# A change to a kernel

A Trainium2 kernel in Tile. Each change is traced through the code before it is run; then its result is given, and at the end why.

## The inputs

From the reference program:

~~~python
D_MODEL = 1024
BATCH = 1
SEQ = 512
DEPTH = 2
N_MIXERS = 2
N_A = (DEPTH + 1) // 2
N_B = DEPTH // 2
MLA_HEADS = 16
MLA_Q_RANK = 512
MLA_KV_RANK = 256
MLA_NOPE = 64
MLA_ROPE = 32
MLA_V = 64
MLA_IN = MLA_Q_RANK + MLA_KV_RANK + MLA_ROPE
DSA_HEADS = 16
DSA_KV_HEADS = 4
DSA_GROUP = DSA_HEADS // DSA_KV_HEADS
DSA_HEAD_DIM = 64
IDX_HEADS = 8
IDX_DIM = 64
TOPK_MAX = 256
DSA_IN = (DSA_HEADS * DSA_HEAD_DIM + 2 * DSA_KV_HEADS * DSA_HEAD_DIM
          + IDX_HEADS * IDX_DIM + IDX_DIM + IDX_HEADS)
MEM_LEN = 256
XA_HEADS = 4
XA_HEAD_DIM = D_MODEL // XA_HEADS
FFN_HIDDEN = -(-8 * D_MODEL // (3 * 256)) * 256
REL_BUCKETS = 32
REL_MAX_DIST = 128
Q_BLOCK = 128
ROPE_BASE = 10000.0
LN_EPS = 1e-5
RMS_EPS = 1e-6
ALPHA = (2 * DEPTH) ** 0.25
BETA = (8 * DEPTH) ** -0.25
kernel_name = "hybrid_mla_dsa_deepnorm_block"
gather_rows = jax.vmap(lambda table, idx: table[idx])
_drawn_inputs = setup_inputs
def setup_inputs(seed: int = 0) -> dict:
    key = jax.random.key(seed)
    ks = jax.random.split(key, 24)
    f32 = jnp.float32
    def w(k, shape, fan_in, scale=1.0):
        return jax.random.normal(k, shape, f32) * (fan_in ** -0.5) * scale
    x = jax.random.normal(ks[0], (BATCH, SEQ, D_MODEL), f32)
    mem = jax.random.normal(ks[1], (BATCH, MEM_LEN, D_MODEL), f32)
    offset = jax.random.randint(ks[2], (BATCH, 1), 0, 1024, dtype=jnp.int32)
    positions = (offset + jnp.arange(SEQ, dtype=jnp.int32)[None, :]).astype(jnp.int32)
    rel_bias = jax.random.normal(ks[3], (REL_BUCKETS, DSA_HEADS), f32) * 0.5
    return {
        "x": x,
        "mem": mem,
        "positions": positions,
        "rel_bias": rel_bias,
        "mla_w_in": w(ks[4], (N_A, D_MODEL, MLA_IN), D_MODEL),
        "mla_q_norm": 1.0 + 0.01 * jax.random.normal(ks[5], (N_A, MLA_Q_RANK), f32),
        "mla_w_uq": w(ks[6], (N_A, MLA_Q_RANK, MLA_HEADS * (MLA_NOPE + MLA_ROPE)), MLA_Q_RANK),
        "mla_kv_norm": 1.0 + 0.01 * jax.random.normal(ks[7], (N_A, MLA_KV_RANK), f32),
        "mla_w_ukv": w(ks[8], (N_A, MLA_KV_RANK, MLA_HEADS * (MLA_NOPE + MLA_V)), MLA_KV_RANK),
        "mla_w_o": w(ks[9], (N_A, MLA_HEADS * MLA_V, D_MODEL), MLA_HEADS * MLA_V, BETA),
        "dsa_w_in": w(ks[10], (N_B, D_MODEL, DSA_IN), D_MODEL),
        "dsa_w_o": w(ks[11], (N_B, DSA_HEADS * DSA_HEAD_DIM, D_MODEL), DSA_HEADS * DSA_HEAD_DIM, BETA),
        "xa_w_q": w(ks[12], (DEPTH, D_MODEL, D_MODEL), D_MODEL),
        "xa_w_kv": w(ks[13], (DEPTH, D_MODEL, 2 * D_MODEL), D_MODEL),
        "xa_w_o": w(ks[14], (DEPTH, D_MODEL, D_MODEL), D_MODEL, BETA),
        "ffn_w_in": w(ks[15], (DEPTH, D_MODEL, 2 * FFN_HIDDEN), D_MODEL),
        "ffn_w_down": w(ks[16], (DEPTH, FFN_HIDDEN, D_MODEL), FFN_HIDDEN, BETA),
        "ln_g": 1.0 + 0.01 * jax.random.normal(ks[17], (DEPTH, 3, D_MODEL), f32),
        "ln_b": 0.01 * jax.random.normal(ks[18], (DEPTH, 3, D_MODEL), f32),
    }
def setup_inputs(seed=0):
    import zlib
    import numpy as np
    out = dict(_drawn_inputs(seed))
    spreads = {}
    factors = {'mla_q_norm': 8.0, 'mla_kv_norm': 8.0}
    for name, (base, spread) in spreads.items():
        noise = np.random.default_rng([zlib.crc32(name.encode()), seed]).standard_normal(out[name].shape)
        drawn = base * np.exp(spread * noise) if base else spread * noise
        out[name] = __import__('jax').numpy.asarray(drawn.astype(out[name].dtype))
    for name, factor in factors.items():
        out[name] = (out[name] * factor).astype(out[name].dtype)
    return out
~~~

## The kernel

This version passes the check below. Parts that the changes do not touch are left out, as marked.

~~~python
import math
from contextlib import ExitStack
import numpy as np
import concourse.bass as bass
import concourse.tile as tile
from concourse import mybir
from concourse.masks import make_identity
from concourse._compat import with_exitstack
F32 = mybir.dt.float32
FR = mybir.dt.float32r
I32 = mybir.dt.int32
AF = mybir.ActivationFunctionType
ALU = mybir.AluOpType
AX = mybir.AxisListType
PSUM = bass.MemoryType.PSUM
DRAM = bass.MemoryType.DRAM
P = 128
S = 512
D = 1024
NT = S // P
NK = D // P
MEM = 256
FFN = 2816
NJ = FFN // P
FFN_GROUPS = ((0, 2), (2, 6), (6, 10), (10, 14), (14, 18), (18, 22))
NG = len(FFN_GROUPS) - 2
F0 = FFN_GROUPS[0][1] * P
FS = FFN_GROUPS[-1][0] * P
ALPHA = 4.0 ** 0.25
LN_EPS = 1e-5
RMS_EPS = 1e-6
BIG = 2.0 ** 100
TOPK = 128
GW = 640
WARM = 9
NV = 256 + 8 + 64
NC0 = 256 + 32 + 16
INV_FREQ = [1.0, 0.5623413324356079, 0.3162277638912201, 0.17782793939113617,
# ... lines 39 to 41 left out
BUCKET_LO = [0, 1, 2, 3, 4, 5, 6, 7, 8, 9, 10, 11, 12, 13, 14, 15, 16, 19, 21, 24, 27, 31, 35, 40,
# ... lines 43 to 60 left out
def tile_hybrid_mla_dsa_deepnorm_block(ctx: ExitStack, tc: tile.TileContext, A: dict, out: bass.AP):
    nc = tc.nc
    cp = ctx.enter_context(tc.tile_pool(name="cp", bufs=1))
    wp = ctx.enter_context(tc.tile_pool(name="wp", bufs=5))
    tp = ctx.enter_context(tc.tile_pool(name="tp", bufs=2))
    pp = ctx.enter_context(tc.tile_pool(name="pp", bufs=4, space=PSUM))
    dp = ctx.enter_context(tc.tile_pool(name="dp", bufs=1, space=DRAM))
    uid = [0]
    def nm(s):
        uid[0] += 1
        return f"{s}_{uid[0]}"
    def t2(dt=F32, shape=(P, 512)):
        return tp.tile(list(shape), dt, tag="t2", name=nm("t2"), bufs=39)
    def t8(dt=FR, shape=(P, 4, 512)):
        return tp.tile(list(shape), dt, tag="t8", name=nm("t8"), bufs=9)
    def small(n=1):
        return tp.tile([P, n], F32, tag="sm", name=nm("sm"), bufs=32)
    def bank(tag, shape=(P, 512)):
        return pp.tile(list(shape), F32, tag=tag, name=nm("ps"))
    def behind(ins):
        return tc.issue_after(ins.ins) if ins else ExitStack()
    high, low, load, power, scaled = ([None] for _ in range(5))
    def split(h, l, src, eng=None, after=None, copy_after=None):
        with behind(copy_after):
            high[0] = nc.scalar.copy(h, src)
        with behind(after):
            low[0] = (eng or nc.vector).tensor_tensor(l, src, h.bitcast(F32), op=ALU.subtract)
    def split_pe(h, l, ps):
        first = nc.scalar.copy(h, ps)
        nc.tensor.matmul(ps, identn, h, start=False, stop=True, skip_group_check=True)
        nc.scalar.copy(l, ps)
        return first
    def chunk(src, shape, eng=None, after=(None, None), copy_after=None):
        n = int(np.prod(shape[1:]))
        raw = wp.tile([P, 1024], F32, tag="raw", name=nm("raw"), bufs=3)
        with behind(after[0]):
            load[0] = nc.sync.dma_start(raw[:, :n], src)
        h = wp.tile([P, 1024], FR, tag="wh", name=nm("wh"))
        l = wp.tile([P, 1024], FR, tag="wl", name=nm("wl"))
        split(h[:, :n], l[:, :n], raw[:, :n], eng, after[1], copy_after)
        if len(shape) == 2:
            return h[:, :n], l[:, :n]
        k = shape[1]
        return (h[:, :n].rearrange("p (k m) -> p k m", k=k), l[:, :n].rearrange("p (k m) -> p k m", k=k))
    def chunk_ahead(src, k):
        n = src.shape[-1]
        raw = wp.tile([P, 1024], F32, tag="raw", name=nm("raw"), bufs=3)
        nc.sync.dma_start(raw[:, :n], src)
        t = t8(FR, (P, 2, 1024))
        h, l = t[:, 0, :n], t[:, 1, :n]
        split(h, l, raw[:, :n])
        return [x.rearrange("p (k m) -> p k m", k=k) for x in (h, l)]
    def mm3(ps, st, mv, start, stop, more=False):
        nc.tensor.matmul(ps, st[0], mv[0], start=start, stop=False, skip_group_check=more)
        nc.tensor.matmul(ps, st[0], mv[1], start=False, stop=False, skip_group_check=more)
        return nc.tensor.matmul(ps, st[1], mv[0], start=False, stop=stop, skip_group_check=more)
    ident = cp.tile([P, P], F32, name="ident")
    make_identity(nc, ident)
    warm = pp.tile([P, 512], F32, tag="b", name="warm")
    for _ in range(WARM):
        nc.tensor.matmul(warm[:, 0:P], ident, ident, start=True, stop=True)
    identn = cp.tile([P, P], FR, name="identn")
    nc.vector.tensor_scalar(identn, ident, -1.0, None, op0=ALU.mult)
    identb = cp.tile([P, P], FR, name="identb")
# ... lines 125 to 127 left out
    nc.gpsimd.affine_select(out=mask[:, 384:512], in_=mask[:, 384:512], pattern=[[-1, 128]],
                            compare_op=ALU.is_ge, fill=-BIG, base=0, channel_multiplier=1)
    cst = cp.tile([P, 8], F32, name="cst")
    mhalf = cp.tile([P, 1], F32, name="mhalf")
    nc.gpsimd.memset(mhalf, -0.5)
    four = cp.tile([P, 1], F32, name="four")
    nc.gpsimd.memset(four, 4.0)
    X = [None, None]
    def x_of(tt):
        return X[tt // 2][:, tt % 2]
    def load_x(src):
        for i in range(2):
            X[i] = t8(F32, (P, 2, D))
            nc.sync.dma_start(X[i], src[2 * P * i:2 * P * i + 2 * P, :].rearrange("(t p) d -> p t d", p=P))
    xsp = dp.tile([S, D], F32, name="xsp")
    scr = dp.tile([5, 16, P, GW], F32, name="scr")
    vscr = dp.tile([16, GW], F32, name="vscr")
    flag = cp.tile([1, 1], I32, name="flag")
    ones = cp.tile([P, 1], F32, name="ones")
    nc.gpsimd.memset(ones, 1.0)
    def hi_lo(src, rows, cols):
        res = []
        for op, arg in ((ALU.arith_shift_right, 16), (ALU.bitwise_and, 0xFFFF)):
            i_ = t2(I32)
            f_ = t2()
            nc.vector.tensor_scalar(i_[:rows, :cols], src, arg, None, op0=op)
            nc.vector.tensor_copy(f_[:rows, :cols], i_[:rows, :cols])
            res.append(f_)
        return res
    raw_x = [t8(F32) for _ in range(2)]
    def threes(tag, dt, bufs=5):
        ts = [wp.tile([P, 1024], dt, tag=tag, name=nm(tag), bufs=bufs) for _ in range(3)]
        return [t[:, 0:3 * NC0].rearrange("p (k m) -> p k m", k=3) for t in ts]
# ... lines 161 to 170 left out
    nc.sync.dma_start(raw_x[1][:, 2:4], xr[3])
    posi = t2(I32)
    nc.sync.dma_start(posi, A["positions"].broadcast_to((P, S)))
    nc.sync.dma_start(cst, A["consts"])
    NR, NC = 73, 7
    def general_bias():
        yield
        pn = t2(I32)
        for i in range(2):
            nc.sync.dma_start(pn[:NR, NC * i:NC * i + NC], A["positions"][0, i:i + NR * NC].rearrange("(p c) -> p c", c=NC))
        fh, fl = hi_lo(pn[:NR, :2 * NC], NR, 2 * NC)
        dd = t2()
        for f_, o in ((fh, 0), (fl, NC)):
            nc.vector.tensor_tensor(dd[:NR, o:o + NC], f_[:NR, NC:2 * NC], f_[:NR, 0:NC], op=ALU.subtract)
        nc.vector.scalar_tensor_tensor(dd[:NR, 0:NC], dd[:NR, 0:NC], 65536.0, dd[:NR, NC:2 * NC], op0=ALU.mult, op1=ALU.add)
        nc.vector.tensor_scalar(dd[:NR, 0:NC], dd[:NR, 0:NC], 1.0, None, op0=ALU.not_equal)
        fm = small()
        nc.vector.tensor_reduce(fm[:NR], dd[:NR, 0:NC], axis=AX.X, op=ALU.max)
        yield
        pf = bank("a")
        nc.tensor.matmul(pf[0:1, 0:1], fm[:NR], ones[:NR], start=True, stop=True)
        fc = small()
        nc.vector.tensor_scalar(fc[0:1], pf[0:1, 0:1], 0.5, None, op0=ALU.is_gt)
        nc.vector.tensor_copy(flag, fc[0:1])
        yield
        g = nc.gpsimd
        r = nc.values_load(flag[0:1, 0:1], engines=(mybir.EngineType.Pool,), min_val=0, max_val=1)
        with tc.If(r != 0):
            pk_, pq_ = t2(I32), t2(I32)
            g.dma_start(pk_, A["positions"].broadcast_to((P, S)))
            for qt in range(NT):
                g.dma_start(pq_[:, qt:qt + 1], A["positions"][0, P * qt:P * qt + P].rearrange("(p c) -> p c", c=1))
            rel = t2()
            g.dma_start(rel, A["rel_bias"].rearrange("(o b) h -> o (b h)", o=1).broadcast_to((P, 512)))
            kh, kl, qh, ql = t2(), t2(), t2(), t2()
            for src, n, h_, l_ in ((pk_, S, kh, kl), (pq_, NT, qh, ql)):
# ... lines 207 to 210 left out
            ge = [t2(F32, (P, P)), t2(F32, (P, P))]
            acc = [t2(F32, (P, 4, P)) for _ in range(4)]
            tmp = t2(F32, (P, 4, P))
            relv = rel.rearrange("p (b h) -> p b h", b=32)
            for qt in range(NT):
                c0 = 127 + 384 - 128 * qt
                for kb in range(qt + 1):
                    ks = slice(P * kb, P * kb + P)
                    g.tensor_scalar(d, kh[:, ks], -1.0, qh[:, qt:qt + 1], op0=ALU.mult, op1=ALU.add)
                    g.tensor_scalar(e, kl[:, ks], -1.0, ql[:, qt:qt + 1], op0=ALU.mult, op1=ALU.add)
                    g.tensor_scalar(d, d, 65536.0, None, op0=ALU.mult)
                    g.tensor_tensor(d, d, e, op=ALU.add)
                    g.memset(ge[0], 1.0)
                    for b in range(32):
                        now, nxt = ge[b % 2], ge[(b + 1) % 2]
                        if b < 31:
                            g.tensor_scalar(nxt, d, float(BUCKET_LO[b + 1]), None, op0=ALU.is_ge)
                            g.tensor_tensor(now, now, nxt, op=ALU.subtract)
                        for c in range(4):
                            dst = acc[c] if b == 0 else tmp
                            g.tensor_tensor(dst, now.unsqueeze(1).broadcast_to((P, 4, P)),
                                            relv[:, b, 4 * c:4 * c + 4].unsqueeze(2).broadcast_to((P, 4, P)), op=ALU.mult)
                            if b:
                                g.tensor_tensor(acc[c], acc[c], tmp, op=ALU.add)
                    for c in range(4):
                        if kb == qt:
                            g.affine_select(out=acc[c], in_=acc[c], pattern=[[0, 4], [-1, P]], compare_op=ALU.is_ge,
                                            fill=-BIG, base=0, channel_multiplier=1)
                        g.dma_start(scr[1 + qt, 4 * c:4 * c + 4, :, c0 + P * kb:c0 + P * kb + P].rearrange("h p k -> p h k"),
                                    acc[c])
        yield
    def bias_table():
        relb = t2()
        nc.sync.dma_start(relb[0:32, 0:16], A["rel_bias"])
        oh = t2()
        nc.sync.dma_start(oh[0:32], A["onehot"][:, 0:S])
        yield
        pb = bank("a")
        nc.tensor.matmul(pb[0:16], relb[0:32, 0:16], oh[0:32], start=True, stop=True)
        vb, vn = t2(), t2(F32, (P, GW - S))
        nc.scalar.mul(vb[0:16], pb[0:16], 8.0)
        nc.sync.dma_start(vscr[:, 0:S], vb[0:16])
        nc.gpsimd.memset(vn[0:16], -BIG)
        nc.sync.dma_start(vscr[:, S:GW], vn[0:16])
        yield
    def bias_rows(h):
        dst = scr[0, h]
        nc.sync.dma_start(bass.AP(tensor=dst.tensor, offset=dst.offset, ap=[[GW + 1, P], [1, GW - 1]]),
                          vscr[h:h + 1, 0:GW - 1].broadcast_to((P, GW - 1)))
    def rstd_of(var, scale, eps):
        a = small()
        nc.vector.tensor_scalar(a, var, scale, eps, op0=ALU.mult, op1=ALU.add)
        b = small()
        power[0] = nc.gpsimd.tensor_tensor(b, a, mhalf, op=ALU.pow)
        return b
    def k_of(tiles, k):
        h, l = tiles[k // 4]
        return h[:, k % 4], l[:, k % 4]
    def load_ln(i, j):
        gb = t8(F32, (P, 2, D))
        nc.sync.dma_start(gb[:, 0], A["ln_g"][i, j:j + 1].broadcast_to((P, D)))
        nc.sync.dma_start(gb[:, 1], A["ln_b"][i, j:j + 1].broadcast_to((P, D)))
        return gb
    LASTS = ((0, 512), (512, 1024))
    TAIL = ((0, 256), (256, 512))
    class Norm:
        def __init__(self, gb, last=False, spill=False):
            self.gb, self.last, self.spill = gb, last, spill
            self.stats = {}
            self.XT = None if last else [(t8(), t8()) for _ in range(2)]
        def stat(self, tt, n, c0=0, c1=512):
            if tt not in self.stats:
                self.stats[tt] = small(24)
                self.ns = {**getattr(self, "ns", {}), tt: 0}
            i = self.ns[tt]
            self.ns[tt] += 1
            nc.vector.bn_stats(self.stats[tt][:, 6 * i:6 * i + 6], x_of(tt)[:, 512 * n + c0:512 * n + c1])
        def finish(self, tt):
            self.affine(tt)
            self.turn(tt)
        def affine(self, tt):
            mv = small(2)
            nc.vector.bn_aggr(mv, self.stats[tt][:, 0:6 * self.ns[tt]].rearrange("p (a b) -> p a b", b=6))
            rs = rstd_of(mv[:, 1:2], 1.0, LN_EPS)
            if self.last:
# ... lines 296 to 300 left out
                for c0, c1 in LASTS:
                    sl = slice(c0, c1)
                    if end or c0 == 0:
                        nc.vector.scalar_tensor_tensor(x_of(tt)[:, sl], x_of(tt)[:, sl], rs, self.gb[:, 1, sl],
                                                       op0=ALU.mult, op1=ALU.add)
                    else:
                        nc.scalar.mul(x_of(tt)[:, sl], x_of(tt)[:, sl], rs)
                        nc.gpsimd.tensor_tensor(x_of(tt)[:, sl], x_of(tt)[:, sl], self.gb[:, 1, sl], op=ALU.add)
                    (nc.scalar if end and c0 else nc.sync).dma_start(out[P * tt:P * tt + P, sl], x_of(tt)[:, sl])
                return
            for n in range(2):
# ... lines 312 to 314 left out
                nc.vector.scalar_tensor_tensor(x_of(tt)[:, sl], x_of(tt)[:, sl], rs, self.gb[:, 1, sl],
                                               op0=ALU.mult, op1=ALU.add)
        def turn(self, tt, after=None):
            if self.last:
                return
            for n in range(2):
                pt = bank("b", (P, 4, P))
                with behind(after):
                    for k in range(4):
                        nc.tensor.transpose(pt[:, k], x_of(tt)[:, 512 * n + P * k:512 * n + P * k + P], ident)
                h, l = self.XT[n]
                split(h[:, :, P * tt:P * tt + P], l[:, :, P * tt:P * tt + P], pt)
            if self.spill:
                nc.sync.dma_start(xsp[P * tt:P * tt + P, :], x_of(tt))
    def residual(ps, tt, n, first, c0=0, c1=512):
        x = x_of(tt)[:, 512 * n + c0:512 * n + c1]
        ps = ps[:, c0:c1]
        if first:
            nc.vector.scalar_tensor_tensor(x, x, ALPHA, ps, op0=ALU.mult, op1=ALU.add)
        else:
            nc.vector.tensor_tensor(x, x, ps, op=ALU.add)
    def out_proj(src, w, kc, norm, *rest):
        parts = out_proj_parts(src, w, kc, *rest)
        next(parts)
        out_proj_rest(parts, norm)
    def out_proj_rest(parts, norm):
        try:
            parts.send(norm)
        except StopIteration:
            pass
    def out_proj_parts(src, w, kc, first, pins=(), pool=0):
        nk = 2 * kc
        def weights(n, c):
            pin = pins[kc * n + c] if pins else (None, None)
            return chunk(w(n, c), (P, 2, 512), nc.gpsimd if pin[1] or kc * n + c < pool else None, pin)
        for n in range(2):
            ws = [weights(n, c) for c in range(kc)] if n else None
            if n == 0:
                ps = [bank("b") for _ in range(NT)]
                for c in range(kc):
# ... lines 355 to 361 left out
                    if c == 1:
                        norm = yield end
                for tt in range(NT):
                    residual(ps[tt], tt, n, first)
# ... lines 366 to 385 left out
    def out_proj_tm(src, w, kc, norm):
        ws = [[chunk(w(n, c), (P, 2, 512)) for c in range(kc)] for n in range(2)]
        for tt in range(NT):
            ts_ = slice(P * tt, P * tt + P)
            def part(ps, n, k, c0, c1):
                sh, sl = src(k)
                wh, wl = ws[n][k // 2]
                return mm3(ps[:, c0:c1], (sh[:, ts_], sl[:, ts_]), (wh[:, k % 2, c0:c1], wl[:, k % 2, c0:c1]),
                           k == 0, k == 2 * kc - 1)
# ... lines 395 to 398 left out
            for n in range(2):
                parts = TAIL if n and norm.last and tt == NT - 1 else ((0, 512),)
                for c0, c1 in parts:
# ... lines 402 to 406 left out
                    if tt and n == 0:
                        norm.affine(tt - 1)
                    residual(ps, tt, n, False, c0, c1)
                    norm.stat(tt, n, c0, c1)
        norm.affine(NT - 1)
    HALVES = ((0, 256), (256, 512))
    def proj(ps, w, XT, cols):
        for k in range(NK):
            xh, xl = k_of(XT, k)
            end = mm3(ps[:, cols[0]:cols[1]], (w[0][:, k], w[1][:, k]),
                      (xh[:, cols[0]:cols[1]], xl[:, cols[0]:cols[1]]), k == 0, k == NK - 1)
        return end
    def proj_tiles(ws, XT, halves, norm=None):
        pss = [bank("a") for _ in ws]
        if halves:
            for cols in HALVES:
                for i, (ps, w) in enumerate(zip(pss, ws)):
                    end = proj(ps, w, XT, cols)
                    if norm and cols[0] == 0 and i in (0, 2):
                        norm.turn(2 + i // 2, end)
        else:
            for ps, w in zip(pss, ws):
                proj(ps, w, XT, (0, 512))
        return pss
    class Softmax:
        def __init__(self, parts):
            self.parts = parts
            self.nb, self.sm = small(4), small(4)
        def exp(self, i, src, scale, in1=None, after=None):
            Sx, nb = self.parts[i], self.nb[:, i:i + 1]
            if in1 is not None:
                nc.vector.tensor_tensor_reduce(out=Sx, in0=src, in1=in1, op0=ALU.add, op1=ALU.min,
                                               scale=-scale, scalar=3e38, accum_out=nb)
                src, scale = Sx, -1.0
            else:
                nc.vector.tensor_reduce(nb, src, axis=AX.X, op=ALU.max)
                nc.vector.tensor_scalar(nb, nb, -scale, None, op0=ALU.mult)
            with behind(after):
                nc.scalar.activation(Sx, src, AF.Exp, bias=nb, scale=scale, accum_out=self.sm[:, i:i + 1])
        def bcast(self, dst):
            rc = small(4)
            nc.vector.reciprocal(rc, self.sm)
            self.spread = nc.gpsimd.tensor_copy(dst, rc.unsqueeze(2).broadcast_to((P, 4, 64)))
            return self.parts
        def normalise(self):
            rc = small(4)
            nc.vector.reciprocal(rc, self.sm)
            for i, Sx in enumerate(self.parts):
                nc.vector.tensor_scalar(Sx, Sx, rc[:, i:i + 1], None, op0=ALU.mult)
            return self.parts
    def ts_of(tt):
        return slice(P * tt, P * tt + P)
    XT = [(t8(), t8()) for _ in range(2)]
# ... lines 460 to 462 left out
    def trig():
# ... lines 464 to 469 left out
        for _ in range(2):
# ... lines 471 to 475 left out
        MAGIC = 1.5 * 2.0 ** 23
        for sh in (20, 10, 0):
            s = 2.0 ** sh
            if sh:
                with behind(low[0] if sh < 20 else None):
                    nc.vector.tensor_scalar(kk, ang, 1.0 / (two_pi * s), MAGIC, op0=ALU.mult, op1=ALU.add)
            else:
                nc.vector.tensor_scalar(kk, ang, 1.0 / two_pi, cst[:, 1:2], op0=ALU.mult, op1=ALU.add)
                nc.vector.tensor_scalar(kk, kk, MAGIC, None, op0=ALU.add)
            nc.vector.tensor_scalar(kk, kk, MAGIC, None, op0=ALU.subtract)
            for q in pieces:
                nc.vector.scalar_tensor_tensor(ang, kk, -q * s, ang, op0=ALU.mult, op1=ALU.add)
            yield
        nc.vector.tensor_scalar(ang, ang, cst[:, 2:3], math.pi, op0=ALU.add, op1=ALU.min)
        nc.vector.tensor_scalar(ang, ang, -math.pi, None, op0=ALU.max)
        nc.scalar.activation(TK, ang, AF.Sin)
        nc.vector.tensor_copy(T0[64:96], TK[0:32])
        nc.scalar.copy(T0[96:128], TK[64:96])
        nc.vector.tensor_copy(T1[0:32], TK[0:32])
        nc.scalar.copy(T1[32:64], TK[64:96])
        yield
    TK, T0, T1 = t2(), t2(), t2()
    nc.gpsimd.memset(T0[0:64], 1.0)
# ... lines 499 to 502 left out
    for c in range(4):
# ... lines 504 to 512 left out
        for i in range(2):
# ... lines 514 to 516 left out
            if k == 0:
                for n, (x_, w_) in enumerate(((xh, wh), (xh, wl), (xl, wh))):
                    for tt in range(NT):
                        nc.tensor.matmul(ps2[tt][:, 0:NC0], x_[:, ts_of(tt)], w_, start=n == 0, stop=False)
                continue
            for tt in range(NT):
                ts_ = ts_of(tt)
                mm3(ps2[tt][:, 0:NC0], (xh[:, ts_], xl[:, ts_]), (wh, wl), False, k == NK - 1)
    steps = trig()
    next(steps)
    krs = []
    for tt in range(NT):
        kr = t2(F32, (P, 2, 2, 32))
        for a in range(2):
            c0 = 256 + 16 * a
            nc.scalar.copy(kr[:, a], ps2[tt][:, c0:c0 + 32].unsqueeze(1).broadcast_to((P, 2, 32)))
        krs.append(kr)
    gq, gkv = t2(), t2()
    nc.sync.dma_start(gq, A["q_norm"].broadcast_to((P, 512)))
    nc.sync.dma_start(gkv[:, 0:256], A["kv_norm"].broadcast_to((P, 256)))
    pk = t2()
    wcq = [chunk(A["w_cq"][c], (P, 2, 512)) for c in range(4)]
    next(steps)
    def rope_key():
        pkb = bank("a")
        for tt in range(NT):
            nc.tensor.transpose(pkb[:, ts_of(tt)], krs[tt].rearrange("p a b c -> p (a b c)"), ident)
        nc.scalar.copy(pk, pkb)
    def rms_t(ps, n, tt, g, dst):
        jk = t2()
        ss = small()
        nc.scalar.activation(jk[:, :n], ps[:, :n], AF.Square, accum_out=ss)
        rs = rstd_of(ss, 1.0 / n, RMS_EPS)
        cn = t2()
        scaled[0] = nc.vector.scalar_tensor_tensor(cn[:, :n], ps[:, :n], rs, g, op0=ALU.mult, op1=ALU.mult)
        pt = bank("b", (P, 4, P))
        for k in range(n // P):
            nc.tensor.transpose(pt[:, k], cn[:, P * k:P * k + P], ident)
        ts_ = slice(P * tt, P * tt + P)
        split(dst[0][:, :, ts_], dst[1][:, :, ts_], pt[:, 0:n // P])
    MSC = 96.0 ** -0.5
    wts = {}
    V = {}
    OF = {}
# ... lines 561 to 575 left out
    for tt in range(NT):
# ... lines 577 to 585 left out
        if tt:
            rms_t(ps2[tt], 256, tt, gkv[:, 0:256], ckv)
            rms_t(psq[tt - 1], 512, tt - 1, gq, cq)
            if tt < 3:
                next(steps)
        if tt == 2:
            ka = t2()
            kb_ = t2()
            nc.vector.tensor_tensor(ka[0:64], pk[0:64], TK[0:64], op=ALU.mult)
            nc.vector.tensor_tensor(kb_[0:64], pk[64:128], TK[64:128], op=ALU.mult)
            nc.vector.tensor_tensor(ka[0:64], ka[0:64], kb_[0:64], op=ALU.add)
    rms_scaled = scaled[0]
    for hv in range(5):
# ... lines 599 to 640 left out
    def mla_scores(h, q):
# ... lines 642 to 645 left out
        for qt in range(NT):
            n = P * (qt + 1)
            N = max(n, 256)
            ps = bank("b")
            ts_ = slice(P * qt, P * qt + P)
            mm3(ps[:, :N], (q[0][:, ts_], q[1][:, ts_]), (k8[:, 2 * e, :N], k8[:, 2 * e + 1, :N]), True, True)
            sx.exp(qt, ps[:, :n], MSC, mask[:, 512 - n:512])
        return sx
    def mla_t(h, sx):
# ... lines 655 to 659 left out
        PT = []
# ... lines 661 to 675 left out
    def outputs(after=None):
        while finished:
            oh_, ol_, of, eng = finished.pop(0)
            split(oh_, ol_, of, eng, copy_after=after)
    def mla_pv(h, PT, after=None):
        pr, e = h // 2, h % 2
        of, rb = OF[pr]
        po = bank("a")
        for kb in range(NT):
# ... lines 685 to 687 left out
            with behind(after if kb == 0 else None):
                nc.tensor.matmul(po[:, m0:], vst, Ph[:, m0:], start=(kb == 0), stop=False)
            nc.tensor.matmul(po[:, m0:], vst, Pl[:, m0:], start=False, stop=(kb == NT - 1))
        tmp = t2()
        nc.scalar.copy(tmp[0:64], po[64:128])
        nc.vector.tensor_tensor(of[64 * e:64 * e + 64], po[0:64], tmp[0:64], op=ALU.add)
        if e == 1:
            pr_ = bank("a")
# ... lines 696 to 704 left out
    table = bias_table()
    next(table)
    OT8 = (t8(), t8())
    qs = {0: mla_proj(0), 1: mla_proj(1)}
    Ss = {0: mla_scores(0, qs[0])}
    qs[2] = mla_proj(2)
    for h in range(16):
        PT = mla_t(h, Ss.pop(h))
# ... lines 713 to 716 left out
        if h == 15:
            parts = out_proj_parts(lambda k: OTs[k], lambda n, c: A["mla_o"][n, c], 4, True, (), 4)
            half = next(parts)
        mla_pv(h, PT, half if h == 15 else None)
        if h + 5 < 16:
            mla_v(h + 5)
        if h == 0:
            next(table)
        else:
            bias_rows(h - 1)
# ... lines 727 to 729 left out
    def load_mem():
        m = []
        for c in range(2):
            raw = wp.tile([P, 4, 256], F32, tag="raw", name=nm("raw"), bufs=3)
            nc.sync.dma_start(raw, A["memT"][c])
            for i in range(2):
                h, l = t2(FR, (P, 2, 256)), t2(FR, (P, 2, 256))
                split(h, l, raw[:, 2 * i:2 * i + 2])
                m += [(h[:, 0], l[:, 0]), (h[:, 1], l[:, 1])]
        return m
# ... lines 740 to 762 left out
    def cross(i, XT, m, kv0):
        OT = []
# ... lines 765 to 767 left out
        steps = iter(())
        def more(n):
            for _ in range(n):
                next(steps, None)
        def q_proj(hd):
            ws = [chunk(A["xa_q"][i, 2 * hd + dt], (P, NK, P)) for dt in range(2)]
            pq = proj_tiles(ws, XT, hd == 0)
            Q = []
            for dt in range(2):
                q = (t2(FR), t2(FR))
                split(q[0], q[1], pq[dt])
                Q.append(q)
            return Q
        def scores(hd, Q):
            Kt = kvs[hd][0]
            Sp = [t2(), t2()]
            sx = Softmax([Sp[qt // 2][:, 256 * (qt % 2):256 * (qt % 2) + 256] for qt in range(NT)])
            for qt in range(NT):
                ps = bank("b" if hd < 2 else "a")
                ts_ = slice(P * qt, P * qt + P)
                for dt in range(2):
                    mm3(ps[:, 0:256], (Q[dt][0][:, ts_], Q[dt][1][:, ts_]), (Kt[0][:, dt], Kt[1][:, dt]), dt == 0, dt == 1)
                sx.exp(qt, ps[:, 0:256], 1.0 / 16.0)
            return sx
        def turned(sx):
            Ss = sx.normalise()
            PT = []
            for mb in range(2):
                pt = bank("a")
                for qt in range(NT):
                    nc.tensor.transpose(pt[:, P * qt:P * qt + P], Ss[qt][:, P * mb:P * mb + P], ident)
                p_ = (t2(FR), t2(FR))
                split(p_[0], p_[1], pt)
                PT.append(p_)
            return PT
# ... lines 803 to 820 left out
        Q = q_proj(0)
        for hd in range(4):
            if hd == 1:
                W = sp_weights(A["xa_og"][i])
            Ss = scores(hd, Q)
            if hd < 3:
                more(1)
                Q = q_proj(hd + 1)
                if hd == 2:
                    ahead += [chunk_ahead(A["ffn_in"][i, 0, gu], NK) for gu in range(2)]
                more(2)
            else:
                more(3)
            PT = turned(Ss)
            if hd < 3:
                more(1)
                kvs[hd + 1] = xa_kv(i, hd + 1, m)
                more(1)
            else:
                more(3)
            pv(hd, PT)
            if hd == 1:
                steps = sp_steps(pairs, W, set())
                more(1)
            elif hd == 2:
                more(1)
        for _ in steps:
            pass
        return OT, ahead
    def sp_operands(e, o):
# ... lines 851 to 855 left out
        split(oh, ol, o)
        g.tensor_tensor(s12[:, lo], e[:, hi], o[:, hi], op=ALU.add)
        g.tensor_tensor(s12[:, hi], s12[:, lo], e[:, lo], op=ALU.subtract)
        g.tensor_tensor(s34[:, lo], e[:, lo], e[:, hi], op=ALU.subtract)
# ... lines 860 to 866 left out
    def sp_weights(src, after=None):
# ... lines 868 to 883 left out
    def sp_steps(pairs, W, touched):
        c1, c2 = [bank("b"), bank("b")], [bank("b"), bank("b")]
        def radd(ps, tt, n):
            x = x_of(tt)[:, 512 * n:512 * n + 512]
            if (tt, n) in touched:
                nc.vector.tensor_tensor(x, x, ps, op=ALU.add)
            else:
                nc.vector.scalar_tensor_tensor(x, x, ALPHA, ps, op0=ALU.mult, op1=ALU.add)
                touched.add((tt, n))
        prods = (("A11", "B11", c1, True, (0, 0)), ("A12", "B21", c2, True, (0, 0)),
                 ("S2", "T2", c1, False, (0, 1)), ("S1", "T1", c2, True, (2, 1)),
                 ("S4", "B22", c2, False, (0, 1)), ("S3", "T3", c1, False, (2, 1)),
                 ("A22", "T4", c1, False, (2, 0)))
        for op, wn, ps, start, (t0, n) in prods:
            h = wp.tile([P, 1024], FR, tag="wh", name=nm("wh"))
            l = wp.tile([P, 1024], FR, tag="wl", name=nm("wl"))
            m = 512 * len(pairs)
            split(h[:, :m], l[:, :m], W[wn])
            if wn == "B21":
                nc.gpsimd.tensor_tensor(W["B21"], W["B21"], W["T2"], op=ALU.subtract)
                W["T4"] = W["B21"]
            yield
            for t in range(2):
                ts_ = slice(P * t, P * t + P)
# ... lines 908 to 911 left out
                radd(ps[t], t0 + t, n)
            yield
    def ffn(i, prev, ahead, norm_of, between=None, tail=None):
        XT = prev.XT
        touched = set()
        steps = iter(())
        def gate(pg, pu):
            sg = t2()
            nc.scalar.activation(sg, pg, AF.Silu)
            nc.vector.tensor_tensor(sg, pu, sg, op=ALU.mult)
            if last:
                hh = (t2(FR), t2(FR))
                split(hh[0], hh[1], sg)
                H.append(hh)
            return sg
        H = []
        for gi, (j0, j1) in enumerate(FFN_GROUPS):
            last = gi == len(FFN_GROUPS) - 1
            if between:
                next(between, None)
            pairs = []
            first = gi == 1
            if gi == 0:
                W = {}
            elif not last and not first:
                WN = sp_weights(A["ffn_dg"][i, gi - 1])
            for j in range(j0, j1, 2):
                if j == 0:
                    ws = ahead + [chunk(A["ffn_in"][i, j + 1, gu], (P, NK, P)) for gu in range(2)]
                    pss = proj_tiles(ws, XT, True, prev)
                    eo = [gate(pss[2 * jj], pss[2 * jj + 1]) for jj in range(2)]
                else:
                    eo = []
                    for jj in (j, j + 1):
                        pgu = []
                        for gu in range(2):
                            w = chunk(A["ffn_in"][i, jj, gu], (P, NK, P))
                            if first and gu:
                                W.update(sp_weights(A["ffn_d0"][i], load[0]))
                                WN = sp_weights(A["ffn_dg"][i, 0])
                                first = False
                            if not first:
                                next(steps, None)
                            ps = bank("a")
                            proj(ps, w, XT, (0, 512))
                            if not first:
                                next(steps, None)
                            pgu.append(ps)
                            if tail and (jj, gu) == (NJ - 1, 0):
# ... lines 961 to 964 left out
            if not last:
                if gi:
                    W = WN
# ... lines 968 to 977 left out
    out_proj_tm(lambda k: OT[k], lambda n, c: A["xa_o"][0, n, c], 2, norm)
    norm = ffn(0, norm, ahead, lambda: Norm(load_ln(0, 2), spill=True), general_bias(),
               lambda: [chunk_ahead(A["w_vi"][:, NV * k0:NV * k1], k1 - k0) for k0, k1 in ((0, 3), (3, 6))])
    r = nc.values_load(flag[0:1, 0:1], engines=(mybir.EngineType.SP,), min_val=0, max_val=1)
    XT = norm.XT
    def stack_q(ps, QA, QB):
        nc.scalar.copy(QA[0:64], ps[0:64])
        nc.scalar.copy(QB[64:128], ps[64:128])
        nc.vector.tensor_tensor(QA[64:128], ps[0:64], QA[0:64].bitcast(F32), op=ALU.subtract)
        nc.vector.tensor_tensor(QB[0:64], ps[64:128], QB[64:128].bitcast(F32), op=ALU.subtract)
    def stack_q_pool(ps, QA, QB):
        f = t2()
        nc.scalar.copy(f, ps)
        nc.scalar.copy(QA[0:64], f[0:64])
        nc.scalar.copy(QB[64:128], f[64:128])
        nc.gpsimd.tensor_tensor(QA[64:128], f[0:64], QA[0:64].bitcast(F32), op=ALU.subtract)
        nc.gpsimd.tensor_tensor(QB[0:64], f[64:128], QB[64:128].bitcast(F32), op=ALU.subtract)
    wvs = ahead[-2:] + [chunk(A["w_vi"][:, 6 * NV:8 * NV], (P, 2, NV))]
    VD = t8(FR, (P, 4, 4, P))
    pk = bank("b")
    wi = cp.tile([P, NT, 8], F32, name="wi")
    for tt in range(NT):
# ... lines 1000 to 1002 left out
            xh, xl = k_of(XT, k)
            w = wvs[k // 3]
            end = mm3(pv[:, 0:NV], (xh[:, ts_], xl[:, ts_]), (w[0][:, k % 3], w[1][:, k % 3]), k == 0, k == NK - 1)
            if (tt, k) in ((0, NK - 1), (2, NK // 2 - 1)):
                norm.turn(2 + tt // 2, end)
        pv4 = pv[:, 0:256].rearrange("p (g d) -> p g d", g=4)
        split(VD[:, tt, :, 0:64], VD[:, tt, :, 64:128], pv4)
        nc.vector.tensor_scalar(wi[:, tt], pv[:, 256:264], 8.0 ** -0.5, None, op0=ALU.mult)
        ki = t2(F32, (P, 2, 64))
        nc.scalar.copy(ki, pv[:, 264:NV].unsqueeze(1).broadcast_to((P, 2, 64)))
        nc.tensor.transpose(pk[:, ts_], ki.rearrange("p a b -> p (a b)"), ident)
    KIA, KIB = t2(FR), t2(FR)
    split(KIA, KIB, pk)
    masks = [None] + [t2() for _ in range(1, NT)]
    for j in range(4):
        pq = bank("a")
        proj(pq, chunk(A["w_qi"][j], (P, NK, P)), XT, (P, S))
        qi = (t2(FR), t2(FR))
        stack_q(pq[:, P:], qi[0][:, P:], qi[1][:, P:])
        for qt in range(1, NT):
            n = P * (qt + 1)
            ts_ = slice(P * qt, P * qt + P)
            acc = masks[qt]
            for e in range(2):
                h = 2 * j + e
                ps = bank("b")
                nc.tensor.matmul(ps[:, :n], qi[e][:, ts_], KIA[:, :n], start=True, stop=False)
                nc.tensor.matmul(ps[:, :n], qi[e][:, ts_], KIB[:, :n], start=False, stop=True)
                rl = t2()
                nc.scalar.activation(rl[:, :n], ps[:, :n], AF.Relu, scale=0.125)
                if h == 0:
                    nc.vector.tensor_scalar(acc[:, :n], rl[:, :n], wi[:, qt, 0:1], None, op0=ALU.mult)
                else:
                    nc.vector.scalar_tensor_tensor(acc[:, :n], rl[:, :n], wi[:, qt, h:h + 1], acc[:, :n],
                                                   op0=ALU.mult, op1=ALU.add)
            if j == 3:
                nc.gpsimd.affine_select(out=acc[:, n - P:n], in_=acc[:, n - P:n], pattern=[[-1, P]],
                                        compare_op=ALU.is_ge, fill=-1e30, base=0, channel_multiplier=1)
    MK = t8()
    def topk(qt, its):
        n = P * (qt + 1)
        acc = masks[qt]
        for it in its:
            m8 = tp.tile([P, 8], F32, tag="m8", name=nm("m8"), bufs=4)
            nc.vector.max(out=m8, in_=acc[:, :n])
            nc.vector.match_replace(out=acc[:, :n], in_to_replace=m8, in_values=acc[:, :n], imm_value=-3e38)
    def make_mask(qt, after=None):
        n = P * (qt + 1)
        mk = MK[:, qt]
        with behind(after):
            nc.scalar.activation(mk[:, :n], masks[qt][:, :n], AF.Relu, bias=four, scale=2.0 ** -125)
        masks[qt] = mk
    todo = [(qt, [i]) for qt in range(1, NT) for i in range(TOPK // 8)]
    NTK, NTI = (5, 5, 5, 5, 5, 4, 4, 4), 2
    KA, KB = [], []
    for j in range(2):
        for _ in range(2):
            topk(*todo.pop(0))
        (pk,) = proj_tiles([chunk(A["w_k"][j], (P, NK, P), nc.gpsimd)], XT, False)
        kt_ = t8()
        for e in range(2):
            ka, kb = kt_[:, 2 * e], kt_[:, 2 * e + 1]
            src = pk[64 * e:64 * e + 64]
            nc.scalar.copy(ka[64 * e:64 * e + 64], src)
            nc.scalar.copy(ka[64 - 64 * e:128 - 64 * e], src)
            ref = ka[64 * e:64 * e + 64].bitcast(F32)
            nc.vector.tensor_tensor(kb[64 * e:64 * e + 64], src, ref, op=ALU.subtract)
            nc.scalar.copy(kb[64 - 64 * e:128 - 64 * e], kb[64 * e:64 * e + 64].bitcast(F32))
            KA.append(ka)
            KB.append(kb)
    def dsa_bias(qt, g):
        n = P * (qt + 1)
        c0 = 127 + 384 - 128 * qt
        if (qt, g) == (1, 0):
            bts = [t2(F32, (P, 2, 256)) for _ in range(2)]
        else:
            bts = [t8(F32, (P, 4, 512)) if qt else t2(F32, (P, 4, P))]
        m = 4 // len(bts)
        for i, bt in enumerate(bts):
            read = nc.sync.dma_start(bt[:, :, 0:n],
                                     scr[bass.ds(r * (1 + qt), 1), 4 * g + m * i:4 * g + m * i + m, :,
                                         c0:c0 + n].rearrange("a h p k -> p (a h) k"))
        reads.append(read)
        return [bts[i // m][:, i % m, 0:n] for i in range(4)]
    Q, OTd = [], {}
    q8 = t8()
    first_bias, reads, spreads, copies, unstored, outs = [], [], [], [], [], []
    def dsa_scores(qt, g):
        n = P * (qt + 1)
        N = max(n, 256)
        ts_ = slice(P * qt, P * qt + P)
        bt = dsa_bias(qt, g) if 4 * qt + g > 4 else first_bias[4 * qt + g]
        sx = Softmax(bt)
        for i in range(4):
            ps = bank("b")
            if qt:
                nc.tensor.matmul(ps[:, :N], identb, masks[qt][:, :N], start=True, stop=False)
            nc.tensor.matmul(ps[:, :N], Q[4 * g + i][:, ts_], KA[g][:, :N], start=qt == 0, stop=False)
            nc.tensor.matmul(ps[:, :N], Q[4 * g + i][:, ts_], KB[g][:, :N], start=False, stop=True)
            sx.exp(i, ps[:, :n], 0.125, bt[i], copies[-1] if copies else None)
        return sx
    def dsa_t(qt, g, sx):
        rb = t2(F32, (P, 4, 64))
        Ss = sx.bcast(rb)
        spreads.append(sx.spread)
        store()
        PT = []
        for kb in range(qt + 1):
            pt = bank("a")
            for i in range(4):
                nc.tensor.matmul(pt[:, P * i:P * i + P], Ss[i][:, P * kb:P * kb + P], ident, is_transpose=True,
                                 start=(i == 0), stop=(i == 3))
            Ph, Pl = t2(FR), t2(FR)
# ... lines 1116 to 1121 left out
    def store():
        while unstored and len(spreads) > unstored[0][1] + 1:
            item, n, OF = unstored.pop(0)
            ts_ = ts_of(item // 4)
            for i in range(2):
                oh_, ol_ = OTd[2 * (item % 4) + i]
                with behind(spreads[n + 1]):
                    nc.gpsimd.tensor_copy(oh_[:, ts_], OF[:, i])
                nc.gpsimd.tensor_tensor(ol_[:, ts_], OF[:, i], oh_[:, ts_].bitcast(F32), op=ALU.subtract)
    def dsa_pv(qt, g, rb, PT):
        ts_ = slice(P * qt, P * qt + P)
        if qt == 0:
            if g < 3:
                for k in (2 * g, 2 * g + 1):
                    OTd[k] = t2(FR), t2(FR)
            else:
                o8 = t8()
                OTd[6], OTd[7] = (o8[:, 0], o8[:, 1]), (o8[:, 2], o8[:, 3])
        po = bank("a")
        for kb in range(qt + 1):
            nc.tensor.matmul(po, VD[:, kb, g], PT[kb][0], start=(kb == 0), stop=False)
            nc.tensor.matmul(po, VD[:, kb, g], PT[kb][1], start=False, stop=(kb == qt))
        tmp = t2()
        outs.append(nc.scalar.copy(tmp[0:64], po[64:128]))
        OF = t2(F32, (P, 2, P))
        ov = po[0:64].rearrange("p (i j q) -> p i j q", j=2, q=P)
        tv = tmp[0:64].rearrange("p (i j q) -> p i j q", j=2, q=P)
        for e in range(2):
            nc.vector.tensor_tensor(OF[64 * e:64 * e + 64], ov[:, :, e], tv[:, :, e], op=ALU.add)
        pr_ = bank("a", (P, 2, P))
        for i in range(2):
            nc.tensor.transpose(pr_[:, i], rb[:, 2 * i:2 * i + 2].rearrange("p a b -> p (a b)"), ident)
        nc.vector.tensor_tensor(OF, OF, pr_, op=ALU.mult)
        if qt < 3:
            unstored.append((4 * qt + g, seq.index(4 * qt + g), OF))
            store()
        else:
            for i in range(2):
                oh_, ol_ = OTd[2 * g + i]
                split(oh_[:, ts_], ol_[:, ts_], OF[:, i])
    items = [(qt, g) for qt in range(NT) for g in range(4)]
    Ss, PT = {}, {}
    def run_s(i):
        if i < 16:
            Ss[i] = dsa_scores(*items[i])
    def run_t(i):
        PT[i] = dsa_t(*items[i], Ss.pop(i))
    steps = {3: "s0", 4: "t0 s1", 5: "p0 t1 s2", 6: "p1 t2 s4", 7: "p2 t4 s5"}
    seq = [0, 1, 2, 4, 5, 3] + list(range(6, 16))
    def run(word):
        kind, i = word[0], int(word[1:])
        if kind == "p":
            dsa_pv(*items[i], *PT.pop(i))
        else:
            (run_s if kind == "s" else run_t)(i)
    for j in range(8):
        if j < 5:
            first_bias.append(dsa_bias(j // 4, j % 4))
        for _ in range(NTK[j]):
            topk(*todo.pop(0))
        if j == 4:
            make_mask(1)
        (pq,) = proj_tiles([chunk(A["w_q"][j], (P, NK, P), nc.gpsimd)], XT, False)
        if j < 2:
            qa, qb = q8[:, 2 * j], q8[:, 2 * j + 1]
        else:
            qa, qb = t2(FR), t2(FR)
        stack_q_pool(pq, qa, qb)
        Q += [qa, qb]
        for word in steps.get(j, "").split():
            run(word)
    for n in range(3, 16):
        if n + 2 < 16:
            run_s(seq[n + 2])
        if n + 1 < 16:
            run_t(seq[n + 1])
        dsa_pv(*items[seq[n]], *PT.pop(seq[n]))
        for _ in range(NTI):
            if todo:
                topk(*todo.pop(0))
        if n in (3, 7):
            make_mask(2 + n // 7, outs[-1])
    pins = [(reads[max(4, 2 * c)] if c > 2 else None, spreads[1 + 2 * c] if c < 5 else None) for c in range(NK)]
    load_x(xsp)
    norm = Norm(load_ln(1, 0))
    out_proj(lambda k: OTd[k], lambda n, c: A["dsa_o"][n, c], 4, norm, True, pins)
    mem = load_mem()
    kv0 = xa_kv(1, 0, mem)
    OT, ahead = cross(1, norm.XT, mem, kv0)
    norm = Norm(load_ln(1, 1))
    out_proj_tm(lambda k: OT[k], lambda n, c: A["xa_o"][1, n, c], 2, norm)
    ffn(1, norm, ahead, lambda: Norm(load_ln(1, 2), last=True))
def _fm(w):
    k, m = w.shape
    return w.reshape(k // P, P, m // P, P).transpose(2, 1, 0, 3).reshape(m // P, P, k)
def _tm(w, kk, n):
    k, m = w.shape
    return w.reshape(k // (P * kk), kk, P, m // n, n).transpose(3, 0, 2, 1, 4).reshape(m // n, k // (P * kk), P, kk * n)
def _quarters(w, pairs):
    w = w.reshape(-1, pairs, 2, P, 2, 512)
    q = [w[:, :, a, :, b].transpose(0, 2, 1, 3) for a, b in ((0, 0), (0, 1), (1, 1), (1, 0))]
    return np.concatenate(q, 2)
def layout(inputs):
    I = {k: np.asarray(v) for k, v in inputs.items()}
    f = {}
    x = I["x"][0]
    f["x"] = x
    f["xT"] = x.T.reshape(4, 2, P, S).transpose(0, 2, 1, 3).reshape(4, P, 1024)
    f["memT"] = I["mem"][0].T.reshape(2, 4, P, MEM).transpose(0, 2, 1, 3).reshape(2, P, 1024)
    f["positions"] = I["positions"]
    f["rel_bias"] = I["rel_bias"]
    w = I["mla_w_in"][0]
    f["w_cq"] = _tm(w[:, :512], 2, 512)[0]
    ckr = np.concatenate([w[:, 512:800], w[:, 768:784]], 1)
    f["w_ckv"] = ckr.reshape(NK, P, NC0).transpose(1, 0, 2).reshape(P, NK * NC0)
    uq = I["mla_w_uq"][0].reshape(512, 16, 96)
    cols = []
    for h in range(16):
        nope, rope = uq[:, h, :64], uq[:, h, 64:]
        rs = [rope, rope[:, 16:], rope[:, :16]]
        cols += [nope] + rs if h % 2 == 0 else rs + [nope]
    uq = np.concatenate(cols, 1)
    f["w_uq"] = uq.reshape(4, P, 8, 256).transpose(2, 1, 0, 3).reshape(8, P, 1024)
    ukv = I["mla_w_ukv"][0].reshape(256, 16, 128)
    f["w_uk"] = _tm(ukv[:, :, :64].reshape(256, 1024), 2, 512)[:, 0]
    f["w_v"] = _tm(ukv[:, :, 64:].reshape(256, 1024), 2, 512)[:, 0]
    f["q_norm"] = I["mla_q_norm"]
    f["kv_norm"] = I["mla_kv_norm"]
    f["mla_o"] = _tm(I["mla_w_o"][0], 2, 512)
    w = I["dsa_w_in"][0]
    f["w_q"] = _fm(w[:, :1024])
# ... lines 1253 to 1269 left out
def kernel(**inputs):
    import concourse.bacc as _bacc
    from concourse.bass_utils import run_bass_kernel_spmd as _run
    f = layout(inputs)
    nc = _bacc.Bacc("TRN2", target_bir_lowering=False, num_devices=1)
    arrays = {f"in_{k}_dram": v for k, v in f.items()}
    A = {k: nc.dram_tensor(f"in_{k}_dram", v.shape, mybir.dt.from_np(v.dtype), kind="ExternalInput").ap()
         for k, v in f.items()}
    out = nc.dram_tensor("out_0_dram", (S, D), F32, kind="ExternalOutput").ap()
# ... lines 1279 to 1283 left out
~~~

## The check

Each version is built for the chip and then run in the instruction-level simulator with its race detector on. The run must end, and the outputs must be finite and agree with the reference within bounds. A version can fail by a data race, a semaphore race, a deadlock, NaN or inf, wrong values, a read of memory that it has not written, or a refusal by the build. The simulator fills memory that was never written with NaN and refuses most reads of bytes that still belong to an earlier tile. Tile gives a tile its slot at its first write; tiles of one tag take their slots in the order in which the code first writes them, while other ready work may be reordered; a deadlock over slots is found when the kernel is built.

## Change 1, to the kernel above

~~~diff
--- before.py
+++ after.py
@@ -1050,10 +1050,38 @@
         n = P * (qt + 1)
         mk = MK[:, qt]
         with behind(after):
-            nc.scalar.activation(mk[:, :n], masks[qt][:, :n], AF.Relu, bias=four, scale=2.0 ** -125)
+            if qt in found:
+                nc.scalar.mul(mk[:, :n], found[qt][:, :n], 4.0)
+            else:
+                nc.scalar.activation(mk[:, :n], masks[qt][:, :n], AF.Relu, bias=four, scale=2.0 ** -125)
         masks[qt] = mk
-    todo = [(qt, [i]) for qt in range(1, NT) for i in range(TOPK // 8)]
-    NTK, NTI = (5, 5, 5, 5, 5, 4, 4, 4), 2
+    def search(qt, eng):
+        n = P * (qt + 1)
+        acc = masks[qt][:, :n]
+        cand = small().bitcast(I32)
+        eng.memset(cand, 0)
+        for b in range(31, -1, -1):
+            cnt, rej, nxt = small(), small().bitcast(I32), small().bitcast(I32)
+            eng.tensor_scalar(MK[:, 0, :n], acc, cand.bitcast(F32), None, op0=ALU.is_ge, op1=ALU.add, accum_out=cnt)
+            eng.tensor_scalar(rej, cnt, TOPK - 0.5, -1.0 if b == 31 else 2.0 ** b, op0=ALU.is_lt, op1=ALU.mult)
+            eng.scalar_tensor_tensor(nxt, cand, 1 << (b - 1) if b else 0, rej, op0=ALU.bitwise_xor, op1=ALU.bitwise_xor)
+            cand = nxt
+            yield
+        T = cand.bitcast(F32)
+        more, need = small(), small()
+        above, eq, pos = (t2() for _ in range(3))
+        eng.tensor_scalar(above[:, :n], acc, T, None, op0=ALU.is_gt, op1=ALU.add, accum_out=more)
+        eng.tensor_scalar(need, more, -1.0, float(TOPK), op0=ALU.mult, op1=ALU.add)
+        eng.tensor_scalar(eq[:, :n], acc, T, None, op0=ALU.is_equal)
+        nc.vector.tensor_tensor_scan(pos[:, :n], ones.broadcast_to((P, n)), eq[:, :n], 0.0, op0=ALU.mult, op1=ALU.add)
+        nc.vector.scalar_tensor_tensor(pos[:, :n], pos[:, :n], need, eq[:, :n], op0=ALU.is_gt, op1=ALU.mult)
+        nc.vector.scalar_tensor_tensor(pos[:, :n], acc, T, pos[:, :n], op0=ALU.is_lt, op1=ALU.max)
+        found[qt] = pos
+        yield
+    found = {}
+    todo = [(qt, [i]) for qt in range(1, 3) for i in range(TOPK // 8)]
+    hunt = search(3, nc.gpsimd if True else nc.vector)
+    NTK, NTI = (4, 4, 4, 4, 3, 3, 3, 3), 1
     KA, KB = [], []
     for j in range(2):
         for _ in range(2):
@@ -1179,6 +1207,8 @@
             first_bias.append(dsa_bias(j // 4, j % 4))
         for _ in range(NTK[j]):
             topk(*todo.pop(0))
+        for _ in range(4):
+            next(hunt, None)
         if j == 4:
             make_mask(1)
         (pq,) = proj_tiles([chunk(A["w_q"][j], (P, NK, P), nc.gpsimd)], XT, False)
@@ -1199,6 +1229,7 @@
         for _ in range(NTI):
             if todo:
                 topk(*todo.pop(0))
+        next(hunt, None)
         if n in (3, 7):
             make_mask(2 + n // 7, outs[-1])
     pins = [(reads[max(4, 2 * c)] if c > 2 else None, spreads[1 + 2 * c] if c < 5 else None) for c in range(NK)]
~~~

### Trace

1. Hunks in order.
 - Hunk 1: `make_mask` gains a branch on `found`. `search` is new and works on Pool: `sm` tiles `cand`, `cnt`, `rej`, `nxt`, `more`, `need`; `t2` tiles `above`, `eq`, `pos`; scratch `MK[:, 0, :n]`. `todo` covers qt 1 and 2, `NTK` becomes (4,4,4,4,3,3,3,3), and `NTI` becomes 1.
 - Hunk 2: four `next(hunt, None)` per `j`, before `make_mask(1)`.
 - Hunk 3: one `next(hunt, None)` per `n`. No PSUM bank and no hand-written semaphore is touched.

2. Are the top-k trips complete before each mask? The K loop takes 2*2 = 4 and `NTK` sums to 28, so 32 in total, which equals 2*16. At `j == 4` the count is 4+4+4+4+4+3 = 23, at least the 16 of qt 1. qt 2 is complete after j = 7, before `make_mask(2 + n // 7, ...)` at n = 3. `topk(*todo.pop(0))` never pops an empty list.

3. Is the search finished before `make_mask(3)`? It yields 32 bit steps plus one final step. Eight `j` trips use 32, and the call at n = 3 runs the tail and sets `found[3] = pos`. `make_mask(3)` is called at n = 7, and the first qt 3 score (item 12) at n = 10. At n = 3 the mask made is qt 2, which is not in `found`, so it takes the old branch.

4. Bit arithmetic, first trip: `cand` = 0, the test is `acc >= 0`. With count at least 128, `rej` = 0 and `nxt` = 0x40000000. With count below 128, `rej` = -1 and `nxt` = 0xBFFFFFFF. On the negative side acceptance leaves bit 30 at 0, and the next xor clears bit 29, giving 0x9FFFFFFF. Rejection flips bit 30 to 1, giving 0xDFFFFFFF. Both moves go the right way, since a larger magnitude is a lower threshold.
 Middle trip, b = 15: `rej` is 0 or 32768.0, exact as int32, and bit 14 is toggled.
 Last trip, b = 0: the xor constant is 0 and `rej` is 0 or 1. Each value is a power of two or -1, so the float to integer conversion is exact.

5. Could a NaN pattern be accepted? Row p of qt 3 has 385+p unmasked finite scores, always at least 128, so the search stops at a finite threshold. A NaN pattern on the positive side would need acceptance of infinity first. Closed by the row count.

6. Does the tail mark the right elements? `more` counts those greater than T and `need` = 128 minus that. `eq` marks ties and the scan ranks them left to right. `is_gt` then `mult` marks excess ties, and `is_lt` then `max` adds all below T. Thus `pos` is 1 for rejected and 0 for kept. The old mask is relu(4 - 3e38 * 2^-125) = relu(4 - 7.05) = 0 for kept and about 4 for the others, -1e30 included. `nc.scalar.mul(..., 4.0)` gives 0 and 4. The values agree.

7. Who else uses `MK[:, 0]`? Masks occupy `MK[:, 1]` to `MK[:, 3]`, and `dsa_scores` guards the read with `if qt:`. The scratch is disjoint and only written. Its output is a whole n = 512 row inside [P, 4, 512].

8. MK is now first written at j = 0 rather than j = 4. Tag `t8` has 9 slots: `XT` 4, `VD` 1, `kt_` 2, MK 1, then `q8` 1, a total of 9. X is released by the spill, while `gb` and the ahead chunks have been read by then. The next `t8` is `dsa_bias(1, 1)` inside `s5` at j = 7, after the last `proj_tiles` on XT. It waits for XT, whose readers precede it in code, so there is no cycle.

9. Tag `t2`, 39 slots, at the tail in n = 3: Q 12, `OTd` 12, masks 2, bias of item 3 one, item 5 with `rb` and four PT tiles 5. The `OF` of item 4 is stored at once, since `len(spreads)` = 5 > 4. That is 32, plus 3 new = 35. Afterwards `masks[3]` is dropped and `pos` takes its place until n = 7. The hidden lines of `dsa_t` may hold more, and no guess is made.

10. Tag `sm`, 32 slots: across a yield only `cand` is carried. A step adds three, and the old `cand` and `cnt` are released by readers on Pool. Softmax holds a few more. This is well under 32.

11. Ordering: `pos` on VectorE reads `eq` and `need` written by Pool, and ScalarE reads `pos`. All are pool tiles whose dependencies are tracked, so semaphores are generated. The Trainium skill's GPSIMD engine reference warns that consecutive Pool instructions do not synchronise its cores. Here each partition's `cnt`, `rej` and `nxt` stay on the same partition, hence the same core, and tracked waits cover them as well.

12. Are the new operands legal on Pool? PSUM is not used: `acc`, `cand` and MK lie in SBUF. Three forms are new there. `eng.tensor_scalar(..., op1=ALU.add, accum_out=cnt)` needs an accumulator output, and `eng.scalar_tensor_tensor(nxt, cand, ..., op0=ALU.bitwise_xor, op1=ALU.bitwise_xor)` needs a fused three-operand raw-bit instruction.
 The skill describes accumulator output and raw-bit mode in its page on DVE scalar operands, as behaviour of the Vector engine. For GPSIMD it names `tensor_tensor`, `iota`, `memset`, copies and cross-partition work. It does not say whether Pool takes the fused form.

13. What do the printed Pool lines show? `general_bias` on VectorE uses one `scalar_tensor_tensor` for `dd*65536 + ...`. Its Pool counterpart is split into `g.tensor_scalar(d, d, 65536.0, ...)` and `g.tensor_tensor(d, d, e, ...)`. The inner Pool loop likewise splits multiply and add through `tmp`, and the last Norm splits the fused affine into `nc.scalar.mul` and `nc.gpsimd.tensor_tensor`. No printed Pool line uses `scalar_tensor_tensor` or `accum_out`. Lines 207 to 210, which might show bitwise work on Pool, are left out. The suspicion stays open and points to a refusal at build.

14. Weighing: counts, slots, tie handling and mask values all close. The riskiest new access is the Pool `scalar_tensor_tensor` with xor, next to `accum_out` on Pool, and no printed line closes either. A refusal would be met at the build on every schedule, ahead of anything else. The forecast is a build refusal, held with moderate confidence, since legality on Pool is inferred from how the kernel splits such operations. Otherwise the version would be expected to pass.

Verdict before the run: the build refuses it (chance of passing: 42 in 100).

### Result

The version was refused by the build.

~~~text
AssertionError: tensor_scalar on nc.gpsimd: accum_out (TensorScalarCacheReduce) is a Vector-engine-only form (neuron-cc: NCC_IBIR766); use nc.vector.tensor_scalar
  line 1311, in kernel: tile_hybrid_mla_dsa_deepnorm_block(tc, A, out)
  line 1211, in tile_hybrid_mla_dsa_deepnorm_block: next(hunt, None)
  line 1065, in search: eng.tensor_scalar(MK[:, 0, :n], acc, cand.bitcast(F32), None, op0=ALU.is_ge, op1=ALU.add, accum_out=cnt)
~~~

## Trying a fix

Step 12 found it: line 1065's `accum_out=cnt`, reached from `next(hunt, None)` at line 1211, is the Vector-only TensorScalarCacheReduce. `hunt = search(3, nc.gpsimd if True else nc.vector)` picks Pool. Choosing `nc.vector` there also cures `accum_out=more` and moves step 12's fused xor.

~~~diff
--- before.py
+++ after.py
@@ -1081,5 +1081,5 @@
     found = {}
     todo = [(qt, [i]) for qt in range(1, 3) for i in range(TOPK // 8)]
-    hunt = search(3, nc.gpsimd if True else nc.vector)
+    hunt = search(3, nc.vector)
     NTK, NTI = (4, 4, 4, 4, 3, 3, 3, 3), 1
     KA, KB = [], []
~~~

Every `eng` call now goes to VectorE, the engine that the message names, so both accumulator counts become legal. The bit search, its 33 yields and the tile counts are unchanged: about 36 of 39 `t2` slots at the tail, with hidden lines of `dsa_t` uncertain. What remains is whether the integer xor form with an immediate and the int32 output of `rej` build and convert as step 4 reckons. A pass is likely. Chance of passing: 83 in 100.

The patched version passed the check.

The pass confirms that the build takes the whole search on VectorE, the xor and the int32 `rej` included; the patched version was not run on a chip. The patch cures the fault, and the same line mends `accum_out=more`. It gives up running the search on Pool. The try calls the tile counts unchanged but writes "about 36" `t2` slots; step 9 counts 35. Whether Pool takes the xor form stays untested, as does each hunk alone.

## Why change 1 failed

The rule comes from the message: `accum_out` on `tensor_scalar` exists only as a Vector-engine form, so the engine bound to `eng` decides. The Trainium skill's page on DVE scalar operands likewise describes the accumulator for the Vector engine. The build stops at this call, before the same trip's xor is reached. Before the change there was no `search`, and no printed line used `accum_out` on Pool.

On a chip. The build refuses this version, so no program exists and nothing reaches a chip.

The trace in hindsight. The forecast was right. Step 12 decided it by naming `accum_out=cnt` on Pool as unclosed, and step 13 supported it from the printed Pool lines. One count is false: step 12 says "Three forms are new there" and names two, the accumulator output and the fused xor. Step 4's "Each value is a power of two or -1" leaves out 0, which converts exactly too. Step 1's "works on Pool" leaves out the three `nc.vector` calls that write `pos`, which step 11 places on VectorE. Step 14's claim that the slots close goes past step 9, which left the hidden lines of `dsa_t` open. Step 14 put the xor `scalar_tensor_tensor` first and `accum_out` second; the message names only `accum_out`. Whether Pool takes the fused xor stays open, since the patched version issues it on VectorE. Its passing supports the bit search, tie handling, mask values and slot counts of steps 2 to 10 within the check. Legality on Pool was an inference from how the kernel splits operations, with lines 207 to 210 and parts of `dsa_t` left out.

To carry over. When a change passes an engine as a parameter, as `search(3, nc.gpsimd ...)` does, check each call made through it against that engine; `tensor_scalar` with `accum_out` is refused on `nc.gpsimd`.
